# A change to a kernel

A Trainium2 kernel in Tile. Each change is traced through the code before it is run; then its result is given, and at the end why.

## The inputs

From the reference program:

~~~python
D_MODEL = 1024
BATCH = 1
SEQ = 1024
DEPTH = 1
D_FF = 2816
F_GROUPS = 4
F_GROUP_CH = 128
F_WIDTH = F_GROUPS * F_GROUP_CH
DA_HEADS = 4
DA_HEAD_DIM = 64
DA_V_DIM = 2 * DA_HEAD_DIM
QK_WIDTH = DA_HEADS * 2 * DA_HEAD_DIM
V_WIDTH = DA_HEADS * DA_V_DIM
GATE_WIDTH = 2 * D_MODEL
IN_WIDTH = F_WIDTH + 2 * QK_WIDTH + V_WIDTH + GATE_WIDTH
REL_BUCKETS = 32
REL_MAX_DIST = 128
Q_BLOCK = 128
NORM_EPS = 1e-6
SUBLN_EPS = 1e-5
kernel_name = "hybrid_fnet_diffattn_macaron_encoder"
_drawn_inputs = setup_inputs
def setup_inputs(seed: int = 0) -> dict:
    key = jax.random.key(seed)
    ks = jax.random.split(key, 24)
    L, D = DEPTH, D_MODEL
    nrm = lambda k, shape, fan_in: jax.random.normal(k, shape, jnp.float32) * fan_in ** -0.5
    gain = lambda k, shape: 1.0 + 0.02 * jax.random.normal(k, shape, jnp.float32)
    return {
        "x": jax.random.normal(ks[0], (BATCH, SEQ, D), jnp.float32),
        "positions": jnp.broadcast_to(jnp.arange(SEQ, dtype=jnp.int32), (BATCH, SEQ)),
        "rel_bias": 0.1 * jax.random.normal(ks[1], (REL_BUCKETS, DA_HEADS), jnp.float32),
        "ffn1_norm": gain(ks[2], (L, D)),
        "ffn1_wg": nrm(ks[3], (L, D, D_FF), D),
        "ffn1_wu": nrm(ks[4], (L, D, D_FF), D),
        "ffn1_wd": nrm(ks[5], (L, D_FF, D), D_FF),
        "mix_norm": gain(ks[6], (L, D)),
        "w_in": nrm(ks[7], (L, D, IN_WIDTH), D),
        "lambda_q1": 0.1 * jax.random.normal(ks[8], (L, DA_HEAD_DIM), jnp.float32),
        "lambda_k1": 0.1 * jax.random.normal(ks[9], (L, DA_HEAD_DIM), jnp.float32),
        "lambda_q2": 0.1 * jax.random.normal(ks[10], (L, DA_HEAD_DIM), jnp.float32),
        "lambda_k2": 0.1 * jax.random.normal(ks[11], (L, DA_HEAD_DIM), jnp.float32),
        "subln_g": gain(ks[12], (L, DA_V_DIM)),
        "w_fourier_out": nrm(ks[13], (L, F_WIDTH, D), F_WIDTH),
        "w_attn_out": nrm(ks[14], (L, V_WIDTH, D), V_WIDTH),
        "w_out": nrm(ks[15], (L, D, D), D),
        "ffn2_norm": gain(ks[16], (L, D)),
        "ffn2_wg": nrm(ks[17], (L, D, D_FF), D),
        "ffn2_wu": nrm(ks[18], (L, D, D_FF), D),
        "ffn2_wd": nrm(ks[19], (L, D_FF, D), D_FF),
        "final_norm": gain(ks[20], (D,)),
    }
def setup_inputs(seed=0):
    import zlib
    import numpy as np
    out = dict(_drawn_inputs(seed))
    spreads = {}
    factors = {'rel_bias': 3.061,
     'ffn1_norm': 5.818,
     'mix_norm': 3.354,
     'lambda_k1': 8.0,
     'lambda_q2': 8.0,
     'subln_g': 164.471,
     'ffn2_norm': 27.487,
     'final_norm': 25.805}
    for name, (base, spread) in spreads.items():
        noise = np.random.default_rng([zlib.crc32(name.encode()), seed]).standard_normal(out[name].shape)
        drawn = base * np.exp(spread * noise) if base else spread * noise
        out[name] = __import__('jax').numpy.asarray(drawn.astype(out[name].dtype))
    for name, factor in factors.items():
        out[name] = (out[name] * factor).astype(out[name].dtype)
    return out
~~~

## The kernel

This version passes the check below. Parts that the changes do not touch are left out, as marked.

~~~python
from contextlib import ExitStack
import numpy as np
import concourse.bass as bass
import concourse.tile as tile
from concourse import mybir
from concourse.masks import make_identity
from concourse._compat import with_exitstack
F32 = mybir.dt.float32
F32R = mybir.dt.float32r
I32 = mybir.dt.int32
AF = mybir.ActivationFunctionType
ALU = mybir.AluOpType
AX = mybir.AxisListType
PSUM = bass.MemoryType.PSUM
DRAM = bass.MemoryType.DRAM
P = 128
S = 1024
D = 1024
DT = D // P
TT = S // P
HS = S // 2
DFF = 2816
NF = DFF // P
H = 4
NB = 32
PITCH = 2048
EPS = 1e-6
SUB_EPS = 1e-5
LAMBDA_INIT = 0.2
THRESHOLDS = (12, 16, 23, 32, 46, 64, 91)
CHUNKS = (2, 4, 4, 4, 4, 4)
HEAD_ROWS = P * (PITCH + 1) + 64
GEN0 = H * HEAD_ROWS
BIAS_SIZE = GEN0 + H * 4 * P * PITCH
@with_exitstack
def encoder_layer(ctx: ExitStack, tc: tile.TileContext, a: dict, out: bass.AP):
    nc = tc.nc
    pe, act, dve, pool, sp = nc.tensor, nc.scalar, nc.vector, nc.gpsimd, nc.sync
    cst = ctx.enter_context(tc.tile_pool(name="cst", bufs=1))
    big = ctx.enter_context(tc.tile_pool(name="big", bufs=1))
    psum = ctx.enter_context(tc.tile_pool(name="psum", bufs=1, space=PSUM))
    dram = ctx.enter_context(tc.tile_pool(name="dram", bufs=1, space=DRAM))
    uid = [0]
    def nm(s):
        uid[0] += 1
        return f"{s}_{uid[0]}"
    def T(pool_, tag, shape, dt=F32, bufs=None):
        kw = {} if bufs is None else {"bufs": bufs}
        return pool_.tile(shape, dt, tag=tag, name=nm(tag), **kw)
    def bank():
        return T(psum, "b", [P, 512], F32, 4)
    def banks2():
        return T(psum, "A", [P, 1024], F32, 2)
    def raw():
        return T(big, "raw", [P, 1024], F32, 3)
    def wtile():
        return T(big, "w", [P, 1024], F32R, 4)
    ident = cst.tile([P, P], F32, name="ident")
    make_identity(nc, ident)
    eps6 = cst.tile([P, 1], F32, name="eps6")
    dve.memset(eps6, EPS)
    eps5 = cst.tile([P, 1], F32, name="eps5")
    dve.memset(eps5, SUB_EPS)
    def split(src, hi, lo, hi_eng=None):
        act.activation(hi, src, AF.Copy)
        dve.tensor_tensor(out=lo, in0=src, in1=hi, op=ALU.subtract)
    def load_w(src):
        r = raw()
        sp.dma_start(out=r, in_=src)
        hi, lo = wtile(), wtile()
        split(r, hi, lo)
        return hi, lo
    small = [0]
    def col(n=1):
        return T(cst, "col", [P, n], F32, 16)
    def rstd_of(ss, scale, eps_t, n=1):
        s = col(n)
        act.activation(s, ss, AF.Sqrt, scale=scale, bias=eps_t)
        r = col(n)
        dve.reciprocal(out=r, in_=s)
        return r
    def normed(xt, gain):
        y = raw()
        ss = col()
        act.activation(y, xt, AF.Square, accum_out=ss)
        r = rstd_of(ss, 1.0 / D, eps6)
        dve.scalar_tensor_tensor(out=y, in0=xt, scalar=r[:, 0:1], in1=gain, op0=ALU.mult, op1=ALU.mult)
        return y
    def to_xn(y, t, xh, xl):
        hh, c = t // 4, (t % 4) * P
        for q in range(2):
            pt = bank()
            for j in range(4):
                pe.transpose(pt[:, j * P:(j + 1) * P], y[:, (4 * q + j) * P:(4 * q + j + 1) * P], ident)
            p3 = pt.rearrange("p (j c) -> p j c", j=4)
            split(p3, xh[hh][:, 4 * q:4 * q + 4, c:c + P], xl[hh][:, 4 * q:4 * q + 4, c:c + P])
    def new_xn():
        xh = [T(big, f"xh{i}", [P, DT, HS], F32R) for i in range(2)]
        xl = [T(big, f"xl{i}", [P, DT, HS], F32R) for i in range(2)]
        return xh, xl
    def proj_half(ps, wh, wl, xh, xl, hh):
        n = 0
        for d in range(DT):
            cs = slice(d * P, (d + 1) * P)
            for w, xx in ((wh, xh), (wh, xl), (wl, xh)):
                pe.matmul(ps, lhsT=w[:, cs], rhs=xx[hh][:, d, :], start=(n == 0), stop=(n == 3 * DT - 1))
                n += 1
    def proj_full(ps, wh, wl, xh, xl):
        n = 0
        for d in range(DT):
            cs = slice(d * P, (d + 1) * P)
            for w, xx in ((wh, xh), (wh, xl), (wl, xh)):
                for hh in range(2):
                    pe.matmul(ps[:, hh * HS:(hh + 1) * HS], lhsT=w[:, cs], rhs=xx[hh][:, d, :],
                              start=(n == 0), stop=(n == 3 * DT - 1))
                n += 1
    def load_gain(src):
        g = T(big, "gain", [P, D], F32)
        sp.dma_start(out=g, in_=src.rearrange("(o d) -> o d", o=1).broadcast_to([P, D]))
        return g
    def ffn(fp, xs, xh, xl, wg, wu, wd, done, middle=None):
        f0 = 0
        for ci, nf in enumerate(CHUNKS):
            hts, wds = [], []
            for j in range(nf):
                f = f0 + j
                gh, gl = load_w(wg[f])
                uh, ul = load_w(wu[f])
                pg, pu = banks2(), banks2()
                hh_t, hl_t = T(fp, f"h{2 * j}", [P, S], F32R), T(fp, f"h{2 * j + 1}", [P, S], F32R)
                if f == 0:
                    for hh in range(2):
                        hs = slice(hh * HS, (hh + 1) * HS)
                        proj_half(pg[:, hs], gh, gl, xh, xl, hh)
                        proj_half(pu[:, hs], uh, ul, xh, xl, hh)
                else:
                    proj_full(pg, gh, gl, xh, xl)
                    proj_full(pu, uh, ul, xh, xl)
                for hh in range(2):
                    hs = slice(hh * HS, (hh + 1) * HS)
                    s = T(fp, "ht", [P, HS], F32, 3)
                    act.activation(s, pg[:, hs], AF.Silu)
                    dve.tensor_tensor(out=s, in0=s, in1=pu[:, hs], op=ALU.mult)
                    split(s, hh_t[:, hs], hl_t[:, hs])
                hts.append((hh_t, hl_t))
                r = raw()
                sp.dma_start(out=r, in_=wd[f * P:(f + 1) * P, :])
                dh, dl = T(fp, f"d{2 * j}", [P, D], F32R), T(fp, f"d{2 * j + 1}", [P, D], F32R)
                split(r, dh, dl)
                wds.append((dh, dl))
                if middle is not None and f == 0:
                    middle()
            last = ci == len(CHUNKS) - 1
            for t in range(TT):
                cs = slice(t * P, (t + 1) * P)
                pd = [bank(), bank()]
                n = 0
                for j in range(nf):
                    for hx, wx in ((0, 0), (0, 1), (1, 0)):
                        for nh in range(2):
                            pe.matmul(pd[nh], lhsT=hts[j][hx][:, cs], rhs=wds[j][wx][:, nh * 512:(nh + 1) * 512],
                                      start=(n == 0), stop=(n == 3 * nf - 1))
                        n += 1
                for nh in range(2):
                    ns = slice(nh * 512, (nh + 1) * 512)
                    dve.scalar_tensor_tensor(out=xs[t][:, ns], in0=pd[nh], scalar=0.5, in1=xs[t][:, ns],
                                             op0=ALU.mult, op1=ALU.add)
                if last:
                    done(t)
            f0 += nf
    bias_d = dram.tile([BIAS_SIZE], F32, name="bias_d")
    gtab_d = dram.tile([H, PITCH], F32, name="gtab_d")
    x1_d = dram.tile([S, D], F32, name="x1_d")
    pos = a["positions"]
    flag = cst.tile([1, 1], I32, name="flag")
    def dap(t, off, dims):
        base = t[tuple([slice(None)] * len(t.shape))]
        return bass.AP(tensor=base.tensor, offset=base.offset + off, ap=dims)
    def limbs(p, n, tag):
        hi = cst.tile([P, n], F32, name=nm("lhi"), tag=f"lhi{tag}")
        lo = cst.tile([P, n], F32, name=nm("llo"), tag=f"llo{tag}")
        ti = T(fpool, "bp", [P, 16], I32, 8)[:, 0:n]
        dve.tensor_scalar(out=ti, in0=p, scalar1=16, scalar2=None, op0=ALU.arith_shift_right)
        dve.tensor_copy(out=hi, in_=ti)
        ti2 = T(fpool, "bp", [P, 16], I32, 8)[:, 0:n]
        dve.tensor_scalar(out=ti2, in0=p, scalar1=65535, scalar2=None, op0=ALU.bitwise_and)
        dve.tensor_copy(out=lo, in_=ti2)
        return hi, lo
    def bias_prepare():
# ... lines 190 to 204 left out
        off = cst.tile([P, 1], F32, name="off")
# ... lines 206 to 209 left out
        anyoff = cst.tile([1, 1], F32, name="anyoff")
        dve.reduce_max(out=anyoff, in_=ptb[0:1, 0:P], axis=AX.X)
        dve.tensor_copy(out=flag, in_=anyoff)
        rb = cst.tile([NB, H], F32, name="rb")
        pool.dma_start(out=rb, in_=a["rel_bias"])
        oh = big.tile([NB, PITCH // 2], F32, tag="raw", name="oh0", bufs=3)
        pool.dma_start(out=oh, in_=a["onehot"][:, 0:1024])
        oh1 = big.tile([NB, PITCH // 2], F32, tag="raw", name="oh1", bufs=3)
# ... lines 218 to 232 left out
    def bias_general(gp, ph, pl):
        rv = nc.values_load(flag[0:1, 0:1], engines=[mybir.EngineType.DVE, mybir.EngineType.SP],
                            min_val=0, max_val=1)
# ... lines 236 to 276 left out
        return rv
    def load_bias(bt, rv, h, i):
        fast = h * HEAD_ROWS + (896 - P * i) + 127
        gen = GEN0 + (h * 4 + i // 2) * P * PITCH + (i % 2) * 1024
        two = dap(bias_d, fast, [[gen - fast, 2], [PITCH, P], [1, S]])
        sp.dma_start(out=bt, in_=two[bass.ds(rv, 1)].rearrange("o p c -> p (o c)"))
    fp = tc.tile_pool(name="ffn1", bufs=1)
# ... lines 284 to 287 left out
        sp.dma_start(out=xt, in_=a["x"][t * P:(t + 1) * P, :])
# ... lines 289 to 291 left out
    xh, xl = new_xn()
    for t in range(TT):
        to_xn(normed(xs[t], gain), t, xh, xl)
    state = {}
    def middle():
        ph, pl = bias_prepare()
        state["rv"] = bias_general(fpool, ph, pl)
    state["gain"] = load_gain(a["mix_norm"])
    state["xn"] = None
    def done1(t):
        sp.dma_start(out=x1_d[t * P:(t + 1) * P, :], in_=xs[t])
        y = normed(xs[t], state["gain"])
        if state["xn"] is None:
            state["xn"] = new_xn()
        to_xn(y, t, *state["xn"])
    ffn(fpool, xs, xh, xl, a["ffn1_wg"], a["ffn1_wu"], a["ffn1_wd"], done1, middle)
    rv = state["rv"]
    xh, xl = state["xn"]
    fp.__exit__(None, None, None)
    ap_ = tc.tile_pool(name="attn", bufs=1)
    apool = ap_.__enter__()
    lv = T(big, "raw", [P, 4, 64], F32, 3)
    for j, name in enumerate(("lambda_q1", "lambda_k1", "lambda_q2", "lambda_k2")):
        sp.dma_start(out=lv[:, j, :], in_=a[name].rearrange("(o d) -> o d", o=1).broadcast_to([P, 64]))
    lsum = cst.tile([P, 2], F32, name="lsum")
# ... lines 317 to 319 left out
    lexp = cst.tile([P, 2], F32, name="lexp")
    act.activation(lexp, lsum, AF.Exp)
    nlam = cst.tile([P, 1], F32, name="nlam")
# ... lines 323 to 325 left out
    sp.dma_start(out=sg, in_=a["subln_g"].rearrange("(o d) -> o d", o=1).broadcast_to([P, P]))
    dve.tensor_scalar(out=sg, in0=sg, scalar1=1.0 - LAMBDA_INIT, scalar2=None, op0=ALU.mult)
    o_s = [None] * H
    oss = cst.tile([P, H * TT], F32, name="oss")
    stk = [None] * H
    def proj_steps(h):
        par = 6 * (h % 2)
        kinds = {}
        q1, q2 = T(apool, f"m{par}", [P, S], F32R), T(apool, f"m{par + 1}", [P, S], F32R)
        kh1, kh2 = T(apool, f"m{par + 2}", [P, S], F32R), T(apool, f"m{par + 3}", [P, S], F32R)
        kl1, kl2 = T(apool, f"m{par + 4}", [P, S], F32R), T(apool, f"m{par + 5}", [P, S], F32R)
        stk[h] = [q1, q2, kh1, kh2, kl1, kl2, None]
        L, U = slice(0, 64), slice(64, 128)
        wh, wl = load_w(a["w_in"][h])
        for hh in range(2):
            hs = slice(hh * HS, (hh + 1) * HS)
            ps = bank()
            proj_half(ps, wh, wl, xh, xl, hh)
            act.activation(q1[L, hs], ps[L, :], AF.Copy, scale=0.125)
            act.activation(q2[U, hs], ps[U, :], AF.Copy, scale=0.125)
            dve.scalar_tensor_tensor(out=q1[U, hs], in0=ps[L, :], scalar=0.125, in1=q1[L, hs],
                                     op0=ALU.mult, op1=ALU.subtract)
            dve.scalar_tensor_tensor(out=q2[L, hs], in0=ps[U, :], scalar=0.125, in1=q2[U, hs],
                                     op0=ALU.mult, op1=ALU.subtract)
            yield
        wh, wl = load_w(a["w_in"][4 + h])
        for hh in range(2):
            hs = slice(hh * HS, (hh + 1) * HS)
            ps = bank()
            proj_half(ps, wh, wl, xh, xl, hh)
            for src, kh, kl in ((L, kh1, kl1), (U, kh2, kl2)):
                for dst in (L, U):
                    act.activation(kh[dst, hs], ps[src, :], AF.Copy)
                for dst in (L, U):
                    dve.tensor_tensor(out=kl[dst, hs], in0=ps[src, :], in1=kh[src, hs], op=ALU.subtract)
            yield
    def proj_v(h):
        wh, wl = load_w(a["w_in"][8 + h])
        vt = T(apool, "v", [P, TT, 2 * P], F32R)
        stk[h][6] = vt
        for hh in range(2):
            ps = bank()
            proj_half(ps, wh, wl, xh, xl, hh)
            vT = T(apool, "vT", [P, HS])
            act.activation(vT, ps, AF.Copy)
            pt = bank()
            for j in range(4):
                pe.transpose(pt[:, j * P:(j + 1) * P], vT[:, j * P:(j + 1) * P], ident)
            p3 = pt.rearrange("p (j c) -> p j c", j=4)
            split(p3, vt[:, 4 * hh:4 * hh + 4, 0:P], vt[:, 4 * hh:4 * hh + 4, P:2 * P])
            yield
    def att_scores(h, i):
        q1, q2, kh1, kh2, kl1, kl2, vt = stk[h]
        cs = slice(i * P, (i + 1) * P)
        bt = T(apool, "bt", [P, S], F32, 2)
        load_bias(bt, rv, h, i)
        s1 = T(apool, "s1", [P, S], F32, 2)
        ls = []
        for c, (q, kh, kl, dst) in enumerate(((q1, kh1, kl1, s1), (q2, kh2, kl2, bt))):
            ps = banks2()
            for n, kk in enumerate((kh, kl)):
                for nh in range(2):
                    ns = slice(nh * 512, (nh + 1) * 512)
                    pe.matmul(ps[:, ns], lhsT=q[:, cs], rhs=kk[:, ns], start=(n == 0), stop=(n == 1))
            mx = col()
            dve.tensor_tensor_reduce(out=dst, in0=ps, in1=bt, scale=1.0, scalar=-3.0e38,
                                     op0=ALU.add, op1=ALU.max, accum_out=mx)
            nmx = col()
            dve.tensor_scalar(out=nmx, in0=mx, scalar1=-1.0, scalar2=None, op0=ALU.mult)
            l = col()
            act.activation(dst, dst, AF.Exp, bias=nmx[:, 0:1], scale=1.0, accum_out=l)
            ls.append(l)
        r1 = col()
        dve.reciprocal(out=r1, in_=ls[0])
        r2 = col()
        dve.reciprocal(out=r2, in_=ls[1])
        c = col()
        dve.scalar_tensor_tensor(out=c, in0=ls[0], scalar=r2[:, 0:1], in1=nlam, op0=ALU.mult, op1=ALU.mult)
        dve.scalar_tensor_tensor(out=s1, in0=bt, scalar=c[:, 0:1], in1=s1, op0=ALU.mult, op1=ALU.add)
        return s1, r1
    def att_out(h, i, s1, r1):
        vt = stk[h][6]
        if o_s[h] is None:
            o_s[h] = T(big, f"x{h}", [P, TT, P])
        where, first = (big, "x") , 4
        if h == H - 1:
            where, first = (apool, "m"), 0
        dth = T(where[0], f"{where[1]}{first + 2 * (i % 2)}", [P, TT, P], F32R)
        dtl = T(where[0], f"{where[1]}{first + 2 * (i % 2) + 1}", [P, TT, P], F32R)
        for q in range(2):
            pt = bank()
            for j in range(4):
                pe.transpose(pt[:, j * P:(j + 1) * P], s1[:, (4 * q + j) * P:(4 * q + j + 1) * P], ident)
            p3 = pt.rearrange("p (j c) -> p j c", j=4)
            split(p3, dth[:, 4 * q:4 * q + 4, :], dtl[:, 4 * q:4 * q + 4, :])
        po = bank()
        n = 0
        for k in range(TT):
            for dd in (dth, dtl):
                pe.matmul(po[:, 0:2 * P], lhsT=dd[:, k, :], rhs=vt[:, k, :], start=(n == 0), stop=(n == 2 * TT - 1))
                n += 1
        o = o_s[h][:, i, :]
        act.activation(o, po[:, 0:P], AF.Copy, scale=r1[:, 0:1])
        dve.scalar_tensor_tensor(out=o, in0=po[:, P:2 * P], scalar=r1[:, 0:1], in1=o, op0=ALU.mult, op1=ALU.add)
        junk = T(apool, "junk", [P, P])
        dve.tensor_tensor_reduce(out=junk, in0=o, in1=o, scale=1.0, scalar=0.0, op0=ALU.mult, op1=ALU.add,
                                 accum_out=oss[:, h * TT + i:h * TT + i + 1])
    ut = []
    def u_steps():
        for pr in range(2):
            ra, rb_ = raw(), raw()
            sp.dma_start(out=ra, in_=a["w_u"][2 * pr])
            sp.dma_start(out=rb_, in_=a["w_u"][2 * pr + 1])
            parts = []
            for kind in range(2):
                f = T(apool, f"m{4 + kind}", [P, DT, 2, 64])
                r3 = ra.rearrange("p (d g c) -> p d g c", d=DT, g=2)
                q3 = rb_.rearrange("p (d g c) -> p d g c", d=DT, g=2)
                dve.tensor_tensor(out=f, in0=r3, in1=q3, op=ALU.add if kind == 0 else ALU.subtract)
                dve.tensor_copy(out=f[:, :, :, 0:1], in_=(r3 if kind == 0 else q3)[:, :, :, 0:1])
                hi, lo = wtile(), wtile()
                ff = f.rearrange("p d g c -> p (d g c)")
                split(ff, hi, lo)
                u = T(big, f"x{4 + 2 * pr + kind}", [P, S])
                for hh in range(2):
                    ps = bank()
                    proj_half(ps, hi, lo, xh, xl, hh)
                    act.activation(u[:, hh * HS:(hh + 1) * HS], ps, AF.Copy)
                    yield
                parts.append(u)
            ut.append(parts)
    for _ in proj_steps(0):
        pass
    pend = None
    for h in range(H):
        nxt = proj_steps(h + 1) if h + 1 < H else u_steps()
        for i in range(TT):
            cur = (h, i, *att_scores(h, i))
            if i > 0:
                next(nxt, None)
            if pend is not None:
                att_out(*pend)
            if i == 0:
                for _ in proj_v(h):
                    pass
            pend = cur
        for _ in nxt:
            pass
    att_out(*pend)
    ap_.__exit__(None, None, None)
    mp_ = tc.tile_pool(name="mix", bufs=1)
    mp = mp_.__enter__()
    def ybt(j, dt=F32):
        return T(mp, f"yb{j}", [P, HS], dt)
    def yat(j, dt=F32):
        return T(mp, f"ya{j}", [P, HS], dt)
    def ot(j, dt=F32):
        return T(mp, f"ot{j}", [P, HS], dt)
# ... lines 484 to 494 left out
    chan = []
    for kind in range(2):
# ... lines 497 to 514 left out
        pt = bank()
# ... lines 516 to 531 left out
        ps = bank()
# ... lines 533 to 544 left out
    A, NY = [], []
# ... lines 546 to 557 left out
    ya = [[None, None] for _ in range(DT)]
    pn = bank()
    ybslot = [0]
    for half in range(2):
        wf = []
        for g in range(4):
            r = T(big, "raw", [P, 512], F32, 3)
            sp.dma_start(out=r, in_=a["w_fourier_out"][g * P:(g + 1) * P, half * 512:(half + 1) * 512])
            wt_ = T(big, "w", [P, 2, 512], F32R, 4)
            split(r, wt_[:, 0, :], wt_[:, 1, :])
            wf.append(wt_)
        cw = []
        for kind, mats, grps in ((1, (0, 1, 2, 3), (0, 1, 2, 3)), (0, (0, 1), (0, 1)), (0, (0, 1), (2, 3)),
# ... lines 571 to 573 left out
            for m_, g in zip(mats, grps):
                ms = slice(m_ * P, (m_ + 1) * P)
                for cpart, wpart in ((0, 0), (0, 1), (1, 0)):
                    pe.matmul(ps, lhsT=chan[kind][cpart][:, ms], rhs=wf[g][:, wpart, :],
# ... lines 578 to 587 left out
        for dmh in range(4):
# ... lines 589 to 606 left out
            dve.tensor_tensor(out=y0, in0=pp, in1=qs, op=ALU.subtract)
            dve.tensor_tensor(out=y1[:, 1:HS], in0=pp[:, HS - 1:0:-1], in1=qs[:, HS - 1:0:-1], op=ALU.add)
            dve.tensor_copy(out=y1[:, 0:1], in_=pn[:, 2 * dm:2 * dm + 1])
            ya[dm] = [y0, y1]
    rs = rstd_of(oss, 1.0 / P, eps5, H * TT)
    oT = []
    for h in range(H):
        hi = T(big, f"x{4 + h}", [P, S], F32R)
        if h == 0:
            lo = [ot(0, F32R), ot(1, F32R)]
# ... lines 617 to 619 left out
        for hh in range(2):
# ... lines 621 to 627 left out
            split(pt, hi[:, hh * HS:(hh + 1) * HS], lo[hh])
        oT.append((hi, lo))
    yb = [[None, None] for _ in range(DT)]
    for dm2 in range(4):
        wh, wl = load_w(a["w_attn_out"][dm2])
        for k in range(2):
            dm = 2 * dm2 + k
            for hh in range(2):
                ps = bank()
# ... lines 637 to 646 left out
    x2 = [None] * TT
    gain2 = load_gain(a["ffn2_norm"])
    xh2 = [None, None]
    xl2 = [None, None]
    for hh in range(2):
        merged = []
        for dm in range(DT):
            ah, al = load_w(a["w_in"][12 + dm])
            bh, bl = load_w(a["w_in"][20 + dm])
            pg = banks2()
            proj_half(pg[:, 0:512], ah, al, xh, xl, hh)
            proj_half(pg[:, 512:1024], bh, bl, xh, xl, hh)
            sa, sb = ot(2 + 2 * (dm % 2)), ot(3 + 2 * (dm % 2))
            for s, y, half in ((sa, ya[dm][hh], 0), (sb, yb[dm][hh], 1)):
                act.activation(s, pg[:, half * 512:half * 512 + 512], AF.Sigmoid)
                dve.tensor_tensor(out=s, in0=s, in1=y, op=ALU.mult)
            m = sa
# ... lines 664 to 671 left out
        for nh in range(2):
            pd = [bank() for _ in range(4)]
            ns = slice(nh * 512, (nh + 1) * 512)
            for dm in range(DT):
                r = T(big, "raw", [P, 512], F32, 3)
                sp.dma_start(out=r, in_=a["w_out"][dm * P:(dm + 1) * P, ns])
                w_ = T(big, "w", [P, 2, 512], F32R, 4)
                split(r, w_[:, 0, :], w_[:, 1, :])
                for t in range(4):
                    cs = slice(t * P, (t + 1) * P)
                    for x_, wi in ((0, 0), (0, 1), (1, 0)):
                        pe.matmul(pd[t], lhsT=merged[dm][x_][:, cs], rhs=w_[:, wi, :],
                                  start=(dm == 0 and x_ == 0 and wi == 0), stop=(dm == DT - 1 and x_ == 1))
            for t in range(4):
                tt = 4 * hh + t
                dve.tensor_tensor(out=x2[tt][:, ns], in0=pd[t], in1=x2[tt][:, ns], op=ALU.add)
        xh2[hh] = T(big, f"xh{hh}", [P, DT, HS], F32R)
        xl2[hh] = T(big, f"xl{hh}", [P, DT, HS], F32R)
        for t in range(4):
            tt = 4 * hh + t
            to_xn(normed(x2[tt], gain2), tt, xh2, xl2)
    mp_.__exit__(None, None, None)
    with tc.tile_pool(name="ffn2", bufs=1) as fpool2:
        gain3 = load_gain(a["final_norm"])
        def done2(t):
            y = normed(x2[t], gain3)
            sp.dma_start(out=out[t * P:(t + 1) * P, :], in_=y)
        ffn(fpool2, x2, xh2, xl2, a["ffn2_wg"], a["ffn2_wu"], a["ffn2_wd"], done2)
def _bucket(rel):
    n = np.abs(rel)
    b = np.minimum(n, 8)
    for t in THRESHOLDS:
        b = b + (n >= t)
    return b + 16 * (rel > 0)
def _hi_lo(c):
    def r12(v):
        m, e = np.frexp(v)
        return np.ldexp(np.rint(m * 4096.0) / 4096.0, e)
    hi = r12(c)
    lo = r12(c - hi)
    return hi.astype(np.float32), lo.astype(np.float32)
# ... lines 713 to 719 left out
        tok.append(np.stack([v.reshape(4, P, 512) for v in _hi_lo(f(ang))]))
    scale = 1.0 / np.sqrt(float(S * P))
# ... lines 722 to 724 left out
    cc, ss = np.cos(ang) * scale, np.sin(ang) * scale
# ... lines 726 to 729 left out
    chan = np.stack([np.stack(_hi_lo(m0)), np.stack(_hi_lo(m1.reshape(P, 512)))])
    return {"onehot": onehot, "dft_tok": np.stack(tok), "dft_chan": chan}
def _tiles(w):
    n = w.shape[1] // P
    return np.ascontiguousarray(w.reshape(DT, P, n, P).transpose(2, 1, 0, 3)).reshape(n, P, DT * P)
# ... lines 735 to 739 left out
        r[k + "_wg"] = _tiles(f[k + "_wg"][0])
        r[k + "_wu"] = _tiles(f[k + "_wu"][0])
# ... lines 742 to 744 left out
    r["w_in"] = _tiles(w[:, 512:])
    u = w[:, :512].reshape(D, 4, P)
    ra = u[:, :, 0:64]
    rb = u[:, :, np.concatenate([[64], np.arange(127, 64, -1)])]
    wu = [v[:, 2 * p:2 * p + 2, :].reshape(D, P) for p in range(2) for v in (ra, rb)]
    r["w_u"] = _tiles(np.concatenate(wu, axis=1))
# ... lines 751 to 760 left out
def _build(arrays):
    import concourse.bacc as bacc
    nc = bacc.Bacc("TRN2", target_bir_lowering=False, num_devices=1)
    aps = {}
    for k, v in arrays.items():
        aps[k] = nc.dram_tensor(f"in_{k}", v.shape, mybir.dt.from_np(v.dtype), kind="ExternalInput").ap()
    o = nc.dram_tensor("out_0", (S, D), F32, kind="ExternalOutput").ap()
    with tile.TileContext(nc) as tc:
        encoder_layer(tc, aps, o)
    return nc
def kernel(**inputs):
    from concourse.bass_utils import run_bass_kernel_spmd
    arrays = _layout(inputs)
    nc = _build(arrays)
    r = run_bass_kernel_spmd(nc, [{f"in_{k}": v for k, v in arrays.items()}], core_ids=[0])
    return np.asarray(r.results[0]["out_0"]).reshape(1, S, D)
~~~

## The check

Each version is built for the chip and then run in the instruction-level simulator with its race detector on. The run must end, and the outputs must be finite and agree with the reference within bounds. A version can fail by a data race, a semaphore race, a deadlock, NaN or inf, wrong values, a read of memory that it has not written, or a refusal by the build. The simulator fills memory that was never written with NaN and refuses most reads of bytes that still belong to an earlier tile. Tile gives a tile its slot at its first write; tiles of one tag take their slots in the order in which the code first writes them, while other ready work may be reordered; a deadlock over slots is found when the kernel is built.

## Change 1, to the kernel above

~~~diff
--- before.py
+++ after.py
@@ -59,8 +59,16 @@
     make_identity(nc, ident)
     eps6 = cst.tile([P, 1], F32, name="eps6")
     dve.memset(eps6, EPS)
-    eps5 = cst.tile([P, 1], F32, name="eps5")
-    dve.memset(eps5, SUB_EPS)
+    waiting = []
+    def defer(units, fn):
+        waiting.append([units, fn])
+    def tick():
+        for w in waiting:
+            w[0] -= 1
+        due = [w for w in waiting if w[0] <= 0]
+        waiting[:] = [w for w in waiting if w[0] > 0]
+        for w in due:
+            w[1]()
     def split(src, hi, lo, hi_eng=None):
         act.activation(hi, src, AF.Copy)
         dve.tensor_tensor(out=lo, in0=src, in1=hi, op=ALU.subtract)
@@ -70,6 +78,24 @@
         hi, lo = wtile(), wtile()
         split(r, hi, lo)
         return hi, lo
+    class Stream:
+        def __init__(self):
+            self.todo, self.ready = [], []
+        def add(self, *fns):
+            self.todo.extend(fns)
+        def prepare(self):
+            if self.todo:
+                self.ready.append(self.todo.pop(0)())
+        def get(self, ahead=True):
+            if not self.ready:
+                self.prepare()
+            r = self.ready.pop(0)
+            if ahead:
+                self.prepare()
+            return r
+    ws = Stream()
+    def weight(src):
+        ws.add(lambda: load_w(src))
     small = [0]
     def col(n=1):
         return T(cst, "col", [P, n], F32, 16)
@@ -98,44 +124,92 @@
         xh = [T(big, f"xh{i}", [P, DT, HS], F32R) for i in range(2)]
         xl = [T(big, f"xl{i}", [P, DT, HS], F32R) for i in range(2)]
         return xh, xl
-    def proj_half(ps, wh, wl, xh, xl, hh):
+    def proj_units(ps, w, xh, xl, hh):
         n = 0
         for d in range(DT):
             cs = slice(d * P, (d + 1) * P)
-            for w, xx in ((wh, xh), (wh, xl), (wl, xh)):
-                pe.matmul(ps, lhsT=w[:, cs], rhs=xx[hh][:, d, :], start=(n == 0), stop=(n == 3 * DT - 1))
+            for wi, xx in ((0, xh), (0, xl), (1, xh)):
+                pe.matmul(ps, lhsT=w[wi][:, cs], rhs=xx[hh][:, d, :], start=(n == 0), stop=(n == 3 * DT - 1))
                 n += 1
-    def proj_full(ps, wh, wl, xh, xl):
+            if d % 2 == 1 and d < DT - 1:
+                yield
+    def proj_half(ps, w, xh, xl, hh):
+        for _ in proj_units(ps, w, xh, xl, hh):
+            pass
+        tick()
+    def proj_full(ps, w, xh, xl):
         n = 0
         for d in range(DT):
             cs = slice(d * P, (d + 1) * P)
-            for w, xx in ((wh, xh), (wh, xl), (wl, xh)):
+            for wi, xx in ((0, xh), (0, xl), (1, xh)):
                 for hh in range(2):
-                    pe.matmul(ps[:, hh * HS:(hh + 1) * HS], lhsT=w[:, cs], rhs=xx[hh][:, d, :],
+                    pe.matmul(ps[:, hh * HS:(hh + 1) * HS], lhsT=w[wi][:, cs], rhs=xx[hh][:, d, :],
                               start=(n == 0), stop=(n == 3 * DT - 1))
                 n += 1
     def load_gain(src):
         g = T(big, "gain", [P, D], F32)
         sp.dma_start(out=g, in_=src.rearrange("(o d) -> o d", o=1).broadcast_to([P, D]))
         return g
+    def load_u(pr, kind, kept):
+        if kind == 0:
+            ra, rb_ = raw(), raw()
+            sp.dma_start(out=ra, in_=a["w_u"][2 * pr])
+            sp.dma_start(out=rb_, in_=a["w_u"][2 * pr + 1])
+            kept.extend((ra, rb_))
+            f = raw()
+        else:
+            f = kept[0]
+        ra, rb_ = kept
+        c0 = (ra if kind == 0 else rb_).rearrange("p (d g c) -> p (d g) c", g=2, c=64)[:, :, 0:1]
+        dve.tensor_tensor(out=f, in0=ra, in1=rb_, op=ALU.add if kind == 0 else ALU.subtract)
+        dve.tensor_copy(out=f.rearrange("p (d g c) -> p (d g) c", g=2, c=64)[:, :, 0:1], in_=c0)
+        hi, lo = wtile(), wtile()
+        split(f, hi, lo)
+        return hi, lo
+    def order_mixer():
+        for h in range(H):
+            for j in range(3):
+                weight(a["w_in"][4 * j + h])
+        for pr in range(2):
+            kept = []
+            for kind in range(2):
+                ws.add(lambda pr=pr, kind=kind, kept=kept: load_u(pr, kind, kept))
+        for half in range(2):
+            for g in range(4):
+                ws.add(lambda half=half, g=g: load_512(a["w_fourier_out"][g * P:(g + 1) * P, half * 512:(half + 1) * 512]))
+        for j in range(4):
+            weight(a["w_attn_out"][j])
+        for hh in range(2):
+            for dm in range(DT):
+                weight(a["w_in"][12 + dm])
+                weight(a["w_in"][20 + dm])
+            for nh in range(2):
+                for dm in range(DT):
+                    ws.add(lambda nh=nh, dm=dm: load_512(a["w_out"][dm * P:(dm + 1) * P, nh * 512:(nh + 1) * 512]))
+    def load_512(src):
+        r = T(big, "raw", [P, 512], F32, 3)
+        sp.dma_start(out=r, in_=src)
+        w_ = T(big, "w", [P, 2, 512], F32R, 4)
+        split(r, w_[:, 0, :], w_[:, 1, :])
+        return w_[:, 0, :], w_[:, 1, :]
     def ffn(fp, xs, xh, xl, wg, wu, wd, done, middle=None):
         f0 = 0
         for ci, nf in enumerate(CHUNKS):
             hts, wds = [], []
             for j in range(nf):
                 f = f0 + j
-                gh, gl = load_w(wg[f])
-                uh, ul = load_w(wu[f])
                 pg, pu = banks2(), banks2()
                 hh_t, hl_t = T(fp, f"h{2 * j}", [P, S], F32R), T(fp, f"h{2 * j + 1}", [P, S], F32R)
                 if f == 0:
+                    w2 = []
                     for hh in range(2):
-                        hs = slice(hh * HS, (hh + 1) * HS)
-                        proj_half(pg[:, hs], gh, gl, xh, xl, hh)
-                        proj_half(pu[:, hs], uh, ul, xh, xl, hh)
+                        for k, ps in enumerate((pg, pu)):
+                            if hh == 0:
+                                w2.append(ws.get())
+                            proj_half(ps[:, hh * HS:(hh + 1) * HS], w2[k], xh, xl, hh)
                 else:
-                    proj_full(pg, gh, gl, xh, xl)
-                    proj_full(pu, uh, ul, xh, xl)
+                    proj_full(pg, ws.get(), xh, xl)
+                    proj_full(pu, ws.get(), xh, xl)
                 for hh in range(2):
                     hs = slice(hh * HS, (hh + 1) * HS)
                     s = T(fp, "ht", [P, HS], F32, 3)
@@ -165,6 +239,7 @@
                     ns = slice(nh * 512, (nh + 1) * 512)
                     dve.scalar_tensor_tensor(out=xs[t][:, ns], in0=pd[nh], scalar=0.5, in1=xs[t][:, ns],
                                              op0=ALU.mult, op1=ALU.add)
+                tick()
                 if last:
                     done(t)
             f0 += nf
@@ -293,6 +368,12 @@
     for t in range(TT):
         to_xn(normed(xs[t], gain), t, xh, xl)
     state = {}
+    for k in ("1", "2"):
+        for f in range(NF):
+            weight(a[f"ffn{k}_wg"][f])
+            weight(a[f"ffn{k}_wu"][f])
+        if k == "1":
+            order_mixer()
     def middle():
         ph, pl = bias_prepare()
         state["rv"] = bias_general(fpool, ph, pl)
@@ -303,7 +384,7 @@
         y = normed(xs[t], state["gain"])
         if state["xn"] is None:
             state["xn"] = new_xn()
-        to_xn(y, t, *state["xn"])
+        defer(2, lambda: to_xn(y, t, *state["xn"]))
     ffn(fpool, xs, xh, xl, a["ffn1_wg"], a["ffn1_wu"], a["ffn1_wd"], done1, middle)
     rv = state["rv"]
     xh, xl = state["xn"]
@@ -327,151 +408,176 @@
     dve.tensor_scalar(out=sg, in0=sg, scalar1=1.0 - LAMBDA_INIT, scalar2=None, op0=ALU.mult)
     o_s = [None] * H
     oss = cst.tile([P, H * TT], F32, name="oss")
-    stk = [None] * H
-    def proj_steps(h):
-        par = 6 * (h % 2)
-        kinds = {}
-        q1, q2 = T(apool, f"m{par}", [P, S], F32R), T(apool, f"m{par + 1}", [P, S], F32R)
-        kh1, kh2 = T(apool, f"m{par + 2}", [P, S], F32R), T(apool, f"m{par + 3}", [P, S], F32R)
-        kl1, kl2 = T(apool, f"m{par + 4}", [P, S], F32R), T(apool, f"m{par + 5}", [P, S], F32R)
-        stk[h] = [q1, q2, kh1, kh2, kl1, kl2, None]
-        L, U = slice(0, 64), slice(64, 128)
-        wh, wl = load_w(a["w_in"][h])
+    l1s = cst.tile([P, H * TT], F32, name="l1s")
+    stk, vTs = [None] * H, [None] * H
+    L, U = slice(0, 64), slice(64, 128)
+    def new_stacks(h):
+        stk[h] = [T(apool, f"m{6 * (h % 2) + j}", [P, S], F32R) for j in range(6)] + [None]
+    def q_evac(h, hh, ps):
+        q1, q2 = stk[h][0:2]
+        hs = slice(hh * HS, (hh + 1) * HS)
+        for q, hi, lo in ((q1, L, U), (q2, U, L)):
+            act.activation(q[hi, hs], ps[hi, :], AF.Copy, scale=0.125)
+            dve.scalar_tensor_tensor(out=q[lo, hs], in0=ps[hi, :], scalar=0.125, in1=q[hi, hs],
+                                     op0=ALU.mult, op1=ALU.subtract)
+    def k_evac(h, hh, ps):
+        hs = slice(hh * HS, (hh + 1) * HS)
+        for src, oth, kh, kl in ((L, U, stk[h][2], stk[h][4]), (U, L, stk[h][3], stk[h][5])):
+            act.activation(kh[src, hs], ps[src, :], AF.Copy)
+            dve.tensor_tensor(out=kl[src, hs], in0=ps[src, :], in1=kh[src, hs], op=ALU.subtract)
+            act.activation(kh[oth, hs], ps[src, :], AF.Copy)
+            act.activation(kl[oth, hs], kl[src, hs], AF.Copy)
+    def qk_units(h):
+        new_stacks(h)
+        for evac in (q_evac, k_evac):
+            w = ws.get()
+            for hh in range(2):
+                ps = bank()
+                yield from proj_units(ps, w, xh, xl, hh)
+                evac(h, hh, ps)
+                yield
+    def v_units(h):
+        w = ws.get()
+        vTs[h] = T(apool, "vT", [P, S])
         for hh in range(2):
-            hs = slice(hh * HS, (hh + 1) * HS)
             ps = bank()
-            proj_half(ps, wh, wl, xh, xl, hh)
-            act.activation(q1[L, hs], ps[L, :], AF.Copy, scale=0.125)
-            act.activation(q2[U, hs], ps[U, :], AF.Copy, scale=0.125)
-            dve.scalar_tensor_tensor(out=q1[U, hs], in0=ps[L, :], scalar=0.125, in1=q1[L, hs],
-                                     op0=ALU.mult, op1=ALU.subtract)
-            dve.scalar_tensor_tensor(out=q2[L, hs], in0=ps[U, :], scalar=0.125, in1=q2[U, hs],
-                                     op0=ALU.mult, op1=ALU.subtract)
+            yield from proj_units(ps, w, xh, xl, hh)
+            act.activation(vTs[h][:, hh * HS:(hh + 1) * HS], ps, AF.Copy)
             yield
-        wh, wl = load_w(a["w_in"][4 + h])
-        for hh in range(2):
-            hs = slice(hh * HS, (hh + 1) * HS)
-            ps = bank()
-            proj_half(ps, wh, wl, xh, xl, hh)
-            for src, kh, kl in ((L, kh1, kl1), (U, kh2, kl2)):
-                for dst in (L, U):
-                    act.activation(kh[dst, hs], ps[src, :], AF.Copy)
-                for dst in (L, U):
-                    dve.tensor_tensor(out=kl[dst, hs], in0=ps[src, :], in1=kh[src, hs], op=ALU.subtract)
-            yield
-    def proj_v(h):
-        wh, wl = load_w(a["w_in"][8 + h])
+    def v_turn(h):
         vt = T(apool, "v", [P, TT, 2 * P], F32R)
         stk[h][6] = vt
         for hh in range(2):
-            ps = bank()
-            proj_half(ps, wh, wl, xh, xl, hh)
-            vT = T(apool, "vT", [P, HS])
-            act.activation(vT, ps, AF.Copy)
             pt = bank()
             for j in range(4):
-                pe.transpose(pt[:, j * P:(j + 1) * P], vT[:, j * P:(j + 1) * P], ident)
+                c = (4 * hh + j) * P
+                pe.transpose(pt[:, j * P:(j + 1) * P], vTs[h][:, c:c + P], ident)
             p3 = pt.rearrange("p (j c) -> p j c", j=4)
             split(p3, vt[:, 4 * hh:4 * hh + 4, 0:P], vt[:, 4 * hh:4 * hh + 4, P:2 * P])
-            yield
-    def att_scores(h, i):
-        q1, q2, kh1, kh2, kl1, kl2, vt = stk[h]
-        cs = slice(i * P, (i + 1) * P)
-        bt = T(apool, "bt", [P, S], F32, 2)
-        load_bias(bt, rv, h, i)
-        s1 = T(apool, "s1", [P, S], F32, 2)
-        ls = []
-        for c, (q, kh, kl, dst) in enumerate(((q1, kh1, kl1, s1), (q2, kh2, kl2, bt))):
-            ps = banks2()
-            for n, kk in enumerate((kh, kl)):
-                for nh in range(2):
-                    ns = slice(nh * 512, (nh + 1) * 512)
-                    pe.matmul(ps[:, ns], lhsT=q[:, cs], rhs=kk[:, ns], start=(n == 0), stop=(n == 1))
-            mx = col()
-            dve.tensor_tensor_reduce(out=dst, in0=ps, in1=bt, scale=1.0, scalar=-3.0e38,
-                                     op0=ALU.add, op1=ALU.max, accum_out=mx)
-            nmx = col()
-            dve.tensor_scalar(out=nmx, in0=mx, scalar1=-1.0, scalar2=None, op0=ALU.mult)
-            l = col()
-            act.activation(dst, dst, AF.Exp, bias=nmx[:, 0:1], scale=1.0, accum_out=l)
-            ls.append(l)
-        r1 = col()
-        dve.reciprocal(out=r1, in_=ls[0])
-        r2 = col()
-        dve.reciprocal(out=r2, in_=ls[1])
-        c = col()
-        dve.scalar_tensor_tensor(out=c, in0=ls[0], scalar=r2[:, 0:1], in1=nlam, op0=ALU.mult, op1=ALU.mult)
-        dve.scalar_tensor_tensor(out=s1, in0=bt, scalar=c[:, 0:1], in1=s1, op0=ALU.mult, op1=ALU.add)
-        return s1, r1
-    def att_out(h, i, s1, r1):
-        vt = stk[h][6]
-        if o_s[h] is None:
-            o_s[h] = T(big, f"x{h}", [P, TT, P])
-        where, first = (big, "x") , 4
-        if h == H - 1:
-            where, first = (apool, "m"), 0
-        dth = T(where[0], f"{where[1]}{first + 2 * (i % 2)}", [P, TT, P], F32R)
-        dtl = T(where[0], f"{where[1]}{first + 2 * (i % 2) + 1}", [P, TT, P], F32R)
+    ut = [[None, None], [None, None]]
+    def u_units():
+        for pr in range(2):
+            for kind in range(2):
+                w = ws.get()
+                u = T(big, f"x{4 + 2 * pr + kind}", [P, S])
+                ut[pr][kind] = u
+                for hh in range(2):
+                    ps = bank()
+                    yield from proj_units(ps, w, xh, xl, hh)
+                    act.activation(u[:, hh * HS:(hh + 1) * HS], ps, AF.Copy)
+                    yield
+    bts, sms, dts = {}, {}, {}
+    def get_bias(g):
+        bts[g] = T(apool, "bt", [P, S], F32, 2)
+        load_bias(bts[g], rv, *divmod(g, TT))
+    def scores(g, c):
+        h, i = divmod(g, TT)
+        q, kh, kl = stk[h][c], stk[h][2 + c], stk[h][4 + c]
+        if c == 0:
+            sms[g] = [T(apool, "s1", [P, S], F32, 2)]
+        dst = sms[g][0] if c == 0 else bts[g]
+        ps = banks2()
+        for n, kk in enumerate((kh, kl)):
+            for nh in range(2):
+                ns = slice(nh * 512, (nh + 1) * 512)
+                pe.matmul(ps[:, ns], lhsT=q[:, i * P:(i + 1) * P], rhs=kk[:, ns], start=(n == 0), stop=(n == 1))
+        mx = col()
+        dve.tensor_tensor_reduce(out=dst, in0=ps, in1=bts[g], scale=1.0, scalar=-3.0e38,
+                                 op0=ALU.add, op1=ALU.max, accum_out=mx)
+        nmx = col()
+        dve.tensor_scalar(out=nmx, in0=mx, scalar1=-1.0, scalar2=None, op0=ALU.mult)
+        l = l1s[:, g:g + 1] if c == 0 else col()
+        act.activation(dst, dst, AF.Exp, bias=nmx[:, 0:1], scale=1.0, accum_out=l)
+        if c == 1:
+            r2, cc = col(), col()
+            dve.reciprocal(out=r2, in_=l)
+            dve.scalar_tensor_tensor(out=cc, in0=l1s[:, g:g + 1], scalar=r2[:, 0:1], in1=nlam,
+                                     op0=ALU.mult, op1=ALU.mult)
+            s1 = sms[g][0]
+            dve.scalar_tensor_tensor(out=s1, in0=bts[g], scalar=cc[:, 0:1], in1=s1, op0=ALU.mult, op1=ALU.add)
+    def turn(g):
+        h, i = divmod(g, TT)
+        s1 = sms.pop(g)[0]
+        if h < H - 1:
+            dth, dtl = (T(big, f"x{4 + 2 * (i % 2) + j}", [P, TT, P], F32R) for j in range(2))
+        else:
+            dth, dtl = (T(apool, f"m{2 * (i % 2) + j}", [P, TT, P], F32R) for j in range(2))
+        dts[g] = (dth, dtl)
         for q in range(2):
             pt = bank()
             for j in range(4):
                 pe.transpose(pt[:, j * P:(j + 1) * P], s1[:, (4 * q + j) * P:(4 * q + j + 1) * P], ident)
             p3 = pt.rearrange("p (j c) -> p j c", j=4)
             split(p3, dth[:, 4 * q:4 * q + 4, :], dtl[:, 4 * q:4 * q + 4, :])
+    def weigh(g):
+        h, i = divmod(g, TT)
+        vt = stk[h][6]
+        if o_s[h] is None:
+            o_s[h] = T(big, f"x{h}", [P, TT, P])
         po = bank()
         n = 0
         for k in range(TT):
-            for dd in (dth, dtl):
+            for dd in dts[g]:
                 pe.matmul(po[:, 0:2 * P], lhsT=dd[:, k, :], rhs=vt[:, k, :], start=(n == 0), stop=(n == 2 * TT - 1))
                 n += 1
+        dts.pop(g)
         o = o_s[h][:, i, :]
-        act.activation(o, po[:, 0:P], AF.Copy, scale=r1[:, 0:1])
-        dve.scalar_tensor_tensor(out=o, in0=po[:, P:2 * P], scalar=r1[:, 0:1], in1=o, op0=ALU.mult, op1=ALU.add)
-        junk = T(apool, "junk", [P, P])
-        dve.tensor_tensor_reduce(out=junk, in0=o, in1=o, scale=1.0, scalar=0.0, op0=ALU.mult, op1=ALU.add,
-                                 accum_out=oss[:, h * TT + i:h * TT + i + 1])
-    ut = []
-    def u_steps():
-        for pr in range(2):
-            ra, rb_ = raw(), raw()
-            sp.dma_start(out=ra, in_=a["w_u"][2 * pr])
-            sp.dma_start(out=rb_, in_=a["w_u"][2 * pr + 1])
-            parts = []
-            for kind in range(2):
-                f = T(apool, f"m{4 + kind}", [P, DT, 2, 64])
-                r3 = ra.rearrange("p (d g c) -> p d g c", d=DT, g=2)
-                q3 = rb_.rearrange("p (d g c) -> p d g c", d=DT, g=2)
-                dve.tensor_tensor(out=f, in0=r3, in1=q3, op=ALU.add if kind == 0 else ALU.subtract)
-                dve.tensor_copy(out=f[:, :, :, 0:1], in_=(r3 if kind == 0 else q3)[:, :, :, 0:1])
-                hi, lo = wtile(), wtile()
-                ff = f.rearrange("p d g c -> p (d g c)")
-                split(ff, hi, lo)
-                u = T(big, f"x{4 + 2 * pr + kind}", [P, S])
-                for hh in range(2):
-                    ps = bank()
-                    proj_half(ps, hi, lo, xh, xl, hh)
-                    act.activation(u[:, hh * HS:(hh + 1) * HS], ps, AF.Copy)
-                    yield
-                parts.append(u)
-            ut.append(parts)
-    for _ in proj_steps(0):
+        act.activation(o, po[:, 0:P], AF.Copy)
+        dve.tensor_tensor(out=o, in0=po[:, P:2 * P], in1=o, op=ALU.add)
+        dve.tensor_tensor_reduce(out=po[:, 2 * P:3 * P], in0=o, in1=o, scale=1.0, scalar=0.0, op0=ALU.mult,
+                                 op1=ALU.add, accum_out=oss[:, g:g + 1])
+    new_stacks(0)
+    w2 = []
+    for hh in range(2):
+        for k, evac in enumerate((q_evac, k_evac)):
+            if hh == 0:
+                w2.append(ws.get())
+            ps = bank()
+            proj_half(ps, w2[k], xh, xl, hh)
+            evac(0, hh, ps)
+    assert not waiting
+    def head_units(h):
+        if h == 0:
+            yield from v_units(0)
+            v_turn(0)
+        if h + 1 < H:
+            yield from qk_units(h + 1)
+            yield from v_units(h + 1)
+        else:
+            yield from u_units()
+    units = None
+    def fill(n):
+        for _ in range(n):
+            next(units, None)
+    get_bias(0)
+    NG = H * TT
+    for g in range(NG + 2):
+        h, i = divmod(g, TT)
+        if i == 0 and h < H:
+            if units is not None:
+                for _ in units:
+                    pass
+            units = head_units(h)
+        per = 2 if h == 0 else 1
+        if g + 1 < NG:
+            get_bias(g + 1)
+        if g < NG:
+            scores(g, 0)
+        fill(1)
+        if 0 <= g - 1 < NG:
+            turn(g - 1)
+        if h == 0:
+            fill(1)
+        if g < NG:
+            scores(g, 1)
+        fill(1)
+        if 0 <= g - 2:
+            weigh(g - 2)
+            if (g - 2) % TT == TT - 1 and g < NG:
+                v_turn(h)
+        fill(1)
+    for _ in units:
         pass
-    pend = None
-    for h in range(H):
-        nxt = proj_steps(h + 1) if h + 1 < H else u_steps()
-        for i in range(TT):
-            cur = (h, i, *att_scores(h, i))
-            if i > 0:
-                next(nxt, None)
-            if pend is not None:
-                att_out(*pend)
-            if i == 0:
-                for _ in proj_v(h):
-                    pass
-            pend = cur
-        for _ in nxt:
-            pass
-    att_out(*pend)
     ap_.__exit__(None, None, None)
     mp_ = tc.tile_pool(name="mix", bufs=1)
     mp = mp_.__enter__()
@@ -559,13 +665,7 @@
     pn = bank()
     ybslot = [0]
     for half in range(2):
-        wf = []
-        for g in range(4):
-            r = T(big, "raw", [P, 512], F32, 3)
-            sp.dma_start(out=r, in_=a["w_fourier_out"][g * P:(g + 1) * P, half * 512:(half + 1) * 512])
-            wt_ = T(big, "w", [P, 2, 512], F32R, 4)
-            split(r, wt_[:, 0, :], wt_[:, 1, :])
-            wf.append(wt_)
+        wf = [ws.get(g < 3) for g in range(4)]
         cw = []
         for kind, mats, grps in ((1, (0, 1, 2, 3), (0, 1, 2, 3)), (0, (0, 1), (0, 1)), (0, (0, 1), (2, 3)),
                                  (0, (2, 3), (0, 1)), (0, (2, 3), (2, 3))):
@@ -574,7 +674,7 @@
             for m_, g in zip(mats, grps):
                 ms = slice(m_ * P, (m_ + 1) * P)
                 for cpart, wpart in ((0, 0), (0, 1), (1, 0)):
-                    pe.matmul(ps, lhsT=chan[kind][cpart][:, ms], rhs=wf[g][:, wpart, :],
+                    pe.matmul(ps, lhsT=chan[kind][cpart][:, ms], rhs=wf[g][wpart],
                               start=(n == 0), stop=(n == tot - 1))
                     n += 1
             if ybslot[0] < 16:
@@ -608,7 +708,12 @@
             dve.tensor_tensor(out=y1[:, 1:HS], in0=pp[:, HS - 1:0:-1], in1=qs[:, HS - 1:0:-1], op=ALU.add)
             dve.tensor_copy(out=y1[:, 0:1], in_=pn[:, 2 * dm:2 * dm + 1])
             ya[dm] = [y0, y1]
-    rs = rstd_of(oss, 1.0 / P, eps5, H * TT)
+    dve.tensor_tensor(out=l1s, in0=l1s, in1=l1s, op=ALU.mult)
+    dve.tensor_scalar(out=l1s, in0=l1s, scalar1=SUB_EPS, scalar2=None, op0=ALU.mult)
+    dve.scalar_tensor_tensor(out=oss, in0=oss, scalar=1.0 / P, in1=l1s, op0=ALU.mult, op1=ALU.add)
+    rs = cst.tile([P, H * TT], F32, name="rs")
+    act.activation(rs, oss, AF.Sqrt)
+    dve.reciprocal(out=rs, in_=rs)
     oT = []
     for h in range(H):
         hi = T(big, f"x{4 + h}", [P, S], F32R)
@@ -629,7 +734,7 @@
         oT.append((hi, lo))
     yb = [[None, None] for _ in range(DT)]
     for dm2 in range(4):
-        wh, wl = load_w(a["w_attn_out"][dm2])
+        wh, wl = ws.get()
         for k in range(2):
             dm = 2 * dm2 + k
             for hh in range(2):
@@ -651,11 +756,9 @@
     for hh in range(2):
         merged = []
         for dm in range(DT):
-            ah, al = load_w(a["w_in"][12 + dm])
-            bh, bl = load_w(a["w_in"][20 + dm])
             pg = banks2()
-            proj_half(pg[:, 0:512], ah, al, xh, xl, hh)
-            proj_half(pg[:, 512:1024], bh, bl, xh, xl, hh)
+            proj_half(pg[:, 0:512], ws.get(), xh, xl, hh)
+            proj_half(pg[:, 512:1024], ws.get(), xh, xl, hh)
             sa, sb = ot(2 + 2 * (dm % 2)), ot(3 + 2 * (dm % 2))
             for s, y, half in ((sa, ya[dm][hh], 0), (sb, yb[dm][hh], 1)):
                 act.activation(s, pg[:, half * 512:half * 512 + 512], AF.Sigmoid)
@@ -673,14 +776,11 @@
             pd = [bank() for _ in range(4)]
             ns = slice(nh * 512, (nh + 1) * 512)
             for dm in range(DT):
-                r = T(big, "raw", [P, 512], F32, 3)
-                sp.dma_start(out=r, in_=a["w_out"][dm * P:(dm + 1) * P, ns])
-                w_ = T(big, "w", [P, 2, 512], F32R, 4)
-                split(r, w_[:, 0, :], w_[:, 1, :])
+                w_ = ws.get()
                 for t in range(4):
                     cs = slice(t * P, (t + 1) * P)
                     for x_, wi in ((0, 0), (0, 1), (1, 0)):
-                        pe.matmul(pd[t], lhsT=merged[dm][x_][:, cs], rhs=w_[:, wi, :],
+                        pe.matmul(pd[t], lhsT=merged[dm][x_][:, cs], rhs=w_[wi],
                                   start=(dm == 0 and x_ == 0 and wi == 0), stop=(dm == DT - 1 and x_ == 1))
             for t in range(4):
                 tt = 4 * hh + t
@@ -689,7 +789,8 @@
         xl2[hh] = T(big, f"xl{hh}", [P, DT, HS], F32R)
         for t in range(4):
             tt = 4 * hh + t
-            to_xn(normed(x2[tt], gain2), tt, xh2, xl2)
+            y = normed(x2[tt], gain2)
+            defer(2 + t if hh == 0 else 1 + t // 2, lambda y=y, tt=tt: to_xn(y, tt, xh2, xl2))
     mp_.__exit__(None, None, None)
     with tc.tile_pool(name="ffn2", bufs=1) as fpool2:
         gain3 = load_gain(a["final_norm"])
~~~

### Trace

1. Hunks in order.
 - `eps5` is replaced by `waiting`, `defer`, `tick`.
 - New `Stream` `ws` prepares one weight ahead (tags `raw` 3, `w` 4).
 - `proj_units` splits a projection in four. `proj_half` ends in `tick()`.
 - `load_u`, `order_mixer`, `load_512` are added.
 - `ffn` takes weights from `ws` and ticks once per `t`.
 - `done1` defers `to_xn` by 2.
 - Attention is rewritten as `scores`, `turn`, `weigh`, `v_turn` and fillers (tags `m`, `v`, `vT`, `bt`, `s1`, `x4`..`x7`, `b`). `l1s` is new and `junk` goes.
 - `rs` is computed by another formula.
 - Fourier, attention-out, gate and `w_out` weights come from `ws`. The second `to_xn` is deferred.

2. Does the stream order match the gets? ffn1 takes g0,u0,g1,u1 and so on, as queued. `order_mixer` queues q,k,v per head. The gets are q0,k0 in the `w2` loop, v0 in `head_units(0)`, then q1,k1,v1 there, q2,k2,v2 in head 1, q3,k3,v3 in head 2, and four u weights in head 3. Next come 8 Fourier, 4 `w_attn_out`, then per `hh` 16 gate weights alternating 12+dm and 20+dm, and 16 `w_out` (nh, dm). The ffn2 weights are last. Every get lines up. `load_512` returns two slices, so `wf[g][wpart]` and `w_[:...]` replaced by `w_[wi]` have the same shape.

3. `w` slots. A [P,1024] pair takes two of four, so current plus ahead fills the tag. At f = 0, getting u0 prepares g1 while g0 is still needed for hh = 1. The g1 split waits for g0's last matmul. Does that matmul need anything behind the split? In ffn1, `xh[1]` is already written. In the Fourier block, `ws.get(g < 3)` stops the look-ahead at the fourth one-slot tile, giving exactly 4. With g = 3 of half 0 nothing is ready, so half 1 prepares on demand. Fourier g0 is prepared at the last u get and holds one slot over the left-out token lines. Whether those use tag `w` is not printed and is not guessed.

4. Deferral in ffn1. At t = 2, the tick runs `to_xn(y0)` before `normed` makes y2, so two `y` are live. After t = 7, y6 has 1 unit and y7 has 2. `lv` takes the third `raw`. In the `w2` loop, the first proj_half reads only `xh[0]` (tokens 0..3, written at t = 2..5). Its tick runs `to_xn(6)`, and the second runs `to_xn(7)`. Only then does hh = 1 read `xh[1]`. `y` and `t` are locals of each `done1` call, and the assert holds.

5. Getting k0 there prepares v0, whose split waits for q0's hh = 1 matmuls, which need `to_xn(7)`, written later in code. Is that a cycle? The transposes of y7 need only y7, a `b` bank and `ident`; their splits write the already placed `xh`. None depends on v0's tiles. Other ready work may be reordered past the blocked split, so the graph has no cycle.

6. Mixer, hh = 0: four `y` are made with no tick between, against three `raw` slots. y3 waits for y0's release, by `to_xn(0)`, which stands after the second proj_half. That projection needs weight 20+0, whose raw comes after y3 in tag order. Does `to_xn(0)` need the projection? It needs y0, the next `b` tile and `xh2[0]`. The old `xh[0]` had its last read in the hh = 0 gates. So `to_xn(0)` is ready: y3 gets a slot, then `to_xn(1)` frees y1 for the weight's raw. No printed `b` tile stands between. Units 2..5 fall due in dm = 0..2, before `xh2[0]` is read in ffn2.

7. Mixer, hh = 1: units 1,1,2,2. y7 needs y4's release, and u0's raw needs y5's. ffn2's first proj_half reads `xh2[0]` and the ready g0, and its tick writes tokens 4, 5. The second writes 6, 7. The hh = 1 reads come afterwards. The g1 split again waits for g0's later matmuls, and those depend on `to_xn(6)` and `to_xn(7)`, which need neither g1 nor its raw. This is acyclic as well, though it leans on reordering. The lambda binds `y=y, tt=tt`.

8. Attention slots. At g: `bt` holds g and g+1. `s1` holds g-1 and g until `turn(g - 1)`. The pair of `turn(g)` is read by `weigh(g)` one pass before `turn(g + 2)` rewrites it. Head 0 has 8 + 24 = 32 units over four fills a pass. `v_turn(0)` runs at the ninth, g = 2's first, before `weigh(0)`. Middle heads: 24 units over 3 × 8 fills. `v_turn(1)` comes at g = 9 after `weigh(7)`; `vTs[2]` is first written later. `m0`..`m5` of head 0 are last read at g = 7 and rewritten in head 1.

9. Last head. u's `x4` is first written at the fourth fill, g = 25. `weigh(22)`, the last reader of `x4`, is at g = 24. `turn(24)` uses `m0`, `m1`, read last by g = 23's scores. At g = 33, `weigh(31)` runs and `g < NG` blocks `v_turn`.

10. `load_u`: kind 0 takes three raws, and kind 1 writes in place over `ra` after kind 0 read it. It is prepared next, with no raw between. Column 0 comes from `ra`, then from untouched `rb_`, as before.

11. Numbers. `turn` passes s1 without r1, so o is l1 times the old o. The mean square gains l1², and `SUB_EPS * l1²` is added, so the normalised result is the same. c = l1·nlam/l2 is unchanged. `kl[oth]` is a copy of `kl[src]`, the same residual. All 32 columns of `oss` and `l1s` are written before `rs`.

12. Legality. `tensor_tensor_reduce` writes fp32 to `po[:, 256:384]`, inside its 2 KiB bank, with both inputs in SBUF. The PSUM page allows 4-byte VectorE writes. The other new VectorE ops have at most one PSUM input. Open accumulation groups in `proj_units` own their bank, so no `first_mm` touches another group (the Trainium skill, PSUM).

13. Space. `big` is 12288 + 16384 + 65536 + 4096 + 32768 = 131072. The attention pool is 49152 + 8192 + 4096 + 8192 + 8192 = 77824. Sum 208896 against about 208 KiB, leaving about 3,900 for `cst` and `sg`. `vT` grows 2048 and `junk` frees 512. The printed `col` width drops from 32 to 1, freeing about 1536 at 32-byte padding, while `l1s` and `rs` add 256 and `eps5` leaves. The net is about +224. Printed `cst` entries are about 2.2 KiB (`ident` 512, `col` 512, `oss`, `l1s`, `rs` 384, `sg` 512, small ones). It fits unless unseen constants exceed the rest.

14. Weighing. No certain fault appears. The riskiest access is the fourth `y` over three `raw` slots, closed by `to_xn(y, tt, xh2, xl2)` needing only y0 and a free bank. Left-out uses of tag `w` and the scheduler's freedom keep some deadlock risk. The forecast is a pass.

Verdict before the run: it passes the check (chance of passing: 73 in 100).

### Result

The version passed the check.

## Why change 1 passed

A near version read memory that it had not written, or went out of bounds:

~~~text
RuntimeError: Attempt to read data for sbuf tensor xh1_1755_12218 (id: 1304) accessed memory that's potentially conflicting with
  - xh1_552_5769 (line 49, id: 418)
~~~

From that version to this one:

~~~diff
--- before.py
+++ after.py
@@ -87,9 +87,10 @@
             if self.todo:
                 self.ready.append(self.todo.pop(0)())
-        def get(self):
+        def get(self, ahead=True):
             if not self.ready:
                 self.prepare()
             r = self.ready.pop(0)
-            self.prepare()
+            if ahead:
+                self.prepare()
             return r
     ws = Stream()
@@ -665,5 +666,5 @@
     ybslot = [0]
     for half in range(2):
-        wf = [ws.get() for g in range(4)]
+        wf = [ws.get(g < 3) for g in range(4)]
         cw = []
         for kind, mats, grps in ((1, (0, 1, 2, 3), (0, 1, 2, 3)), (0, (0, 1), (0, 1)), (0, (0, 1), (2, 3)),
@@ -790,5 +791,5 @@
             tt = 4 * hh + t
             y = normed(x2[tt], gain2)
-            defer(2 + t, lambda y=y, tt=tt: to_xn(y, tt, xh2, xl2))
+            defer(2 + t if hh == 0 else 1 + t // 2, lambda y=y, tt=tt: to_xn(y, tt, xh2, xl2))
     mp_.__exit__(None, None, None)
     with tc.tile_pool(name="ffn2", bufs=1) as fpool2:
~~~

The place that breaks most easily is `xh2[1]`, tokens 4 to 7. Between the second `defer` loop for `hh == 1` and ffn2's first read there are only two ticks. At `f == 0` the order is pg and pu for hh = 0, then pg for hh = 1, and `proj_half` ticks after each.

The near version's `defer(2 + t, ...)` gives units 2, 3, 4, 5. After two ticks only token 4 has been transposed, so the next `proj_half` reads columns of the new `xh1` tile that nothing has written. They still hold the mixer's `xh[1]`, which shares tag `xh1`. The message names such a pair, `xh1_1755_12218` against `xh1_552`. That these two are the ffn2 and mixer tiles is likely, from the tag and the order.

This version's `1 + t // 2` gives 1, 1, 2, 2. The first tick writes tokens 4 and 5, the second 6 and 7, before any hh = 1 read. For `hh == 0`, units 2 to 5 fall due in dm = 0 to 2 of the next gate loop, long before ffn2.

Rule: a deferred write must come due before the first read in code order, since Tile only orders a read after writes already issued. It comes from the code, and the message shows its breach.

On a chip. No chip run of this version is shown, and a pass in the simulator leaves that open.

The trace in hindsight. The forecast was right. Step 7 decided it: it counted ffn2's two ticks against units 1, 1, 2, 2 and placed both before the hh = 1 reads, the very place where the near version fails. Step 14 ranked another access riskiest, the fourth `y` over three `raw` slots. The result settles that doubt for the build, together with the slot cycles weighed in steps 3, 5 and 7. It also settles the space sum of step 13 (131072 + 77824 = 208896, against about 208 KiB), whose `cst` part rested on left-out lines. Step 3's open question, whether the left-out token lines use tag `w`, is settled only in that no deadlock followed.

To carry over. When writes are deferred by a count of ticks, list the ticks that really run before the first read of each half of the destination, and compare them with the largest count. A reused tag leaves old bytes under anything not yet written.
